# A change to a kernel

A Trainium2 kernel in Tile. Each change is traced through the code before it is run; then its result is given, and at the end why.

## The inputs

From the reference program:

~~~python
D_MODEL = 1024
BATCH = 1
SEQ = 2048
DEPTH = 1
HEAD_DIM = 64
N_HEADS_A = 8
N_KV_A = 2
N_HEADS_B = 8
N_KV_B = 2
WIDTH_A = N_HEADS_A * HEAD_DIM
WIDTH_B = N_HEADS_B * HEAD_DIM
MIX_WIDTH = WIDTH_A + WIDTH_B
Q_BLOCK = 128
WINDOW = 128
GRID_W = 64
ROPE_THETA = 10000.0
EPS = 1e-6
D_FF = ((8 * D_MODEL + 3 * 256 - 1) // (3 * 256)) * 256
IN_COLS = (N_HEADS_A + 2 * N_KV_A + N_HEADS_B + 2 * N_KV_B) * HEAD_DIM
SPLITS = tuple(int(s) for s in np.cumsum([WIDTH_A, N_KV_A * HEAD_DIM, N_KV_A * HEAD_DIM,
                                           WIDTH_B, N_KV_B * HEAD_DIM])[:])
kernel_name = "hybrid_axial_global_windowed_sink_gqa_encoder"
_drawn_inputs = setup_inputs
def setup_inputs(seed: int = 0) -> dict:
    key = jax.random.key(seed)
    ks = jax.random.split(key, 16)
    f32 = jnp.float32
    def gain(k, n):
        return 1.0 + 0.05 * jax.random.normal(k, (DEPTH, n), f32)
    def dense(k, fan_in, fan_out):
        return jax.random.normal(k, (DEPTH, fan_in, fan_out), f32) * fan_in ** -0.5
    return {
        "x": jax.random.normal(ks[0], (BATCH, SEQ, D_MODEL), f32),
        "norm_mix_pre": gain(ks[1], D_MODEL),
        "w_in": dense(ks[2], D_MODEL, IN_COLS),
        "q_norm_a": gain(ks[3], HEAD_DIM),
        "k_norm_a": gain(ks[4], HEAD_DIM),
        "sink_b": 0.5 * jax.random.normal(ks[5], (DEPTH, N_HEADS_B), f32),
        "group_norm_a": gain(ks[6], WIDTH_A),
        "group_norm_b": gain(ks[7], WIDTH_B),
        "w_out": dense(ks[8], MIX_WIDTH, D_MODEL),
        "norm_mix_post": gain(ks[9], D_MODEL),
        "norm_ffn_pre": gain(ks[10], D_MODEL),
        "w_gate": dense(ks[11], D_MODEL, D_FF),
        "w_up": dense(ks[12], D_MODEL, D_FF),
        "w_down": dense(ks[13], D_FF, D_MODEL),
        "norm_ffn_post": gain(ks[14], D_MODEL),
    }
def setup_inputs(seed=0):
    import zlib
    import numpy as np
    out = dict(_drawn_inputs(seed))
    spreads = {}
    factors = {'sink_b': 8.0}
    for name, (base, spread) in spreads.items():
        noise = np.random.default_rng([zlib.crc32(name.encode()), seed]).standard_normal(out[name].shape)
        drawn = base * np.exp(spread * noise) if base else spread * noise
        out[name] = __import__('jax').numpy.asarray(drawn.astype(out[name].dtype))
    for name, factor in factors.items():
        out[name] = (out[name] * factor).astype(out[name].dtype)
    return out
~~~

## The kernel

This version passes the check below. Parts that the changes do not touch are left out, as marked.

~~~python
from contextlib import ExitStack
import numpy as np
import concourse.bass as bass
import concourse.tile as tile
from concourse import mybir
from concourse.masks import make_identity
from concourse._compat import with_exitstack
F32 = mybir.dt.float32
F32R = mybir.dt.float32r
AF = mybir.ActivationFunctionType
ALU = mybir.AluOpType
AX = mybir.AxisListType
PSUM = bass.MemoryType.PSUM
DRAM = bass.MemoryType.DRAM
P = 128
S = 2048
D = 1024
NT = S // P
NK = D // P
HD = 64
DFF = 2816
NFF = DFF // P
CH = 512
# ... lines 24 to 28 left out
AHEAD = 3
NPH = 6
NPL = 4
LATE = 3
GAP = 400
GAP2 = 1000
RC = 3
NM = 5
LAG = AHEAD + LATE + RC + NM + 2
POOL_KT = tuple(k for k in range(NT) if k not in (7, 14, 15))
DVE_HI = (2, 6, 10)
PREP_NS = 500
# ... lines 41 to 43 left out
TAILW = 30000
EARLY = 4
EARLY_NS = 2000
KV_NS = 3500
ES_ROW = 96
B0 = 432
# ... lines 50 to 58 stand in the diff
E1 = 12
def f32(ap):
    return ap.bitcast(F32)
def r32(ap):
    return ap.bitcast(F32R)
ROWS = (slice(0, HD), slice(HD, P))
def mix(*streams):
    live = [[0.0, total, gen] for total, gen in streams]
    while live:
        s = min(live, key=lambda e: e[0] / e[1])
        try:
            s[0] += next(s[2])
        except StopIteration:
            live.remove(s)
def chain(*gens):
    for g in gens:
        yield from g
# ... lines 76 to 88 left out
def rearranged(shape, pattern, sizes):
    left, right = (axes_of(s) for s in pattern.split("->"))
# ... lines 91 to 107 left out
        self.shape, self.dtype, self.pool, self.key, self.real, self.name = tuple(shape), dtype, pool, key, real, name
        self.reads, self.writes = [], []
        self.left, self.end, self.slot = 0, 0.0, None
        self.last = {}
class View:
# ... lines 113 to 116 left out
    def __getitem__(self, idx):
        items = idx if isinstance(idx, tuple) else (idx,)
# ... lines 119 to 148 left out
    return View(root, root.shape, root.dtype, tuple((0, n) for n in root.shape), list(range(len(root.shape))), [])
# ... lines 150 to 156 left out
        self.plan, self.name, self.bufs, self.side, self.psum = plan, name, bufs, side, psum
        self.real, self.close_real, self.opened = None, None, None
        self.roots = []
    def tile(self, shape, dtype, tag=None, bufs=None, name=None):
        root = Root(shape, dtype, self, (self, tag), name=name)
        slots = self.plan.slots.setdefault(root.key, [None] * (bufs or self.bufs))
        assert len(slots) == (bufs or self.bufs)
        self.plan.queue.setdefault(root.key, []).append(root)
        self.roots.append(root)
        return view(root)
class Op:
    def __init__(self, n, eng, call, args, kw, cost):
        self.n, self.eng, self.call, self.args, self.kw, self.cost = n, eng, call, args, kw, cost
        self.deps, self.users, self.roots = set(), [], []
        self.ready, self.end = 0.0, None
class Recorder:
    def __init__(self, plan, eng, real):
        self.plan, self.eng, self.real = plan, eng, real
# ... lines 175 to 180 left out
class Plan:
    def __init__(self, layer, look=0.0):
        self.layer, self.nc, self.look = layer, layer.nc, look
        self.ops, self.slots, self.queue = [], {}, {}
# ... lines 185 to 244 left out
    def pool(self, name, bufs, side, psum):
        p = PlannedPool(self, name, bufs, side, psum)
        def opening():
            p.real, p.close_real = self.layer.real_pool(name, bufs, side, psum)
        p.opened = self.event(opening)
        def close():
            users = {o for o in self.ops if any(r.pool is p for r in o.roots)}
            self.event(lambda: p.close_real(), users)
        return p, close
# ... lines 254 to 257 left out
    def order(self):
        left, heads, ready, parked = {}, {k: 0 for k in self.queue}, {e: [] for e in (None, "PE", "ACT", "DVE", "POOL", "SP")}, {}
# ... lines 260 to 266 left out
        avail = {e: 0.0 for e in ready}
# ... lines 268 to 271 left out
        seq = []
        def slot_time(op):
            t = 0.0
            for r in op.roots:
                if r.pool is None:
                    continue
                if r.slot is not None:
                    for e, end in r.last.items():
                        if e != op.eng:
                            t = max(t, end + self.latency(e, op.eng))
                    continue
                q, f = self.queue[r.key], free[r.key]
                while heads[r.key] < len(q) and q[heads[r.key]].slot is not None:
                    heads[r.key] += 1
                if not f or (q[heads[r.key]] is not r and (len(f) == 1 or r.key[1] not in LOOSE)):
# ... lines 287 to 314 stand in the diff
                    f = free[r.key]
# ... lines 316 to 321 stand in the diff
                avail["SP"] = start + 450
                dma = max(dma, start + 1100) + op.cost
                op.end = dma
            else:
                op.end = avail[op.eng] = start + op.cost
            for r in op.roots:
                r.left -= 1
                r.end = max(r.end, op.end)
                if r.pool is not None and r.pool.psum:
# ... lines 331 to 336 stand in the diff
                left[u] -= 1
                if not left[u]:
                    lst = ready[u.eng]
                    j = len(lst)
# ... lines 341 to 346 stand in the diff
        real = lambda a: a.real() if isinstance(a, View) else a
        with self.layer.tc.manual_schedule():
            for op in self.order():
                for r in op.roots:
                    if r.pool is not None and r.real is None:
                        r.real = r.pool.real.tile(list(r.shape), r.dtype, tag=f"{r.key[1]}_{r.slot}", bufs=1, name=r.name)
                if op.eng is None:
# ... lines 354 to 356 left out
class Layer:
    def __init__(self, ctx, tc, ins, out):
        self.tc, self.nc, self.plan = tc, tc.nc, None
# ... lines 360 to 402 left out
        self.plan = self.nc = Plan(self)
    def unplanned(self):
        plan, self.plan, self.nc = self.plan, None, self.tc.nc
        plan.issue()
        for name, v in list(vars(self).items()):
            if isinstance(v, View) and v.root.pool is None:
                setattr(self, name, v.real())
            elif isinstance(v, list) and v and isinstance(v[0], View) and v[0].root.pool is None:
                setattr(self, name, [e.real() for e in v])
            elif isinstance(v, list) and v and isinstance(v[0], list):
                setattr(self, name, [[e.real() for e in w] for w in v])
    def pool(self, name, bufs=1, side="left", psum=False):
        return (self.plan.pool if self.plan else self.real_pool)(name, bufs, side, psum)
    def real_pool(self, name, bufs, side, psum):
        kw = {"space": PSUM} if psum else {}
        c = ExitStack()
        p = c.enter_context(self.tc.tile_pool(name=name, bufs=bufs, side=side, reuse_waits="tile", **kw))
        return p, c.close
    def load(self, dst, src, eng=None):
        (eng or self.nc.sync).dma_start(out=dst, in_=src)
    def bcast_row(self, dst, src):
        self.load(dst, src.partition_broadcast(P))
    def rsqrt(self, out, ssq, n, w):
        nc = self.nc
        ms = self.sm.tile([P, 16], F32, tag="ms", name="ms")
        nc.vector.tensor_scalar(ms[:, :w], ssq, 1.0 / n, EPS, op0=ALU.mult, op1=ALU.add)
        nc.gpsimd.tensor_tensor(out, ms[:, :w], self.mhalf[:, :w], op=ALU.pow)
    def bank(self, pool, tag, bufs=1):
        return pool.tile([P, 512], F32, tag=tag, bufs=bufs, name=tag)
    def mm_bank(self):
# ... lines 433 to 439 stand in the diff
        self.ps_p = ps_p
        self.wp, close_wp = self.pool("wp", 2)
        self.wq, close_wq = self.pool("wq", 1, side="right")
        self.load(self.gpre, self.i["norm_mix_pre"].rearrange("(k p) -> p k", p=P))
# ... lines 444 to 453 left out
        mix((2 * 15552, self.proj((0, 1))), (24000, self.wait(20000, self.prep(2))))
        for t in range(2, NT):
# ... lines 456 to 466 left out
            if not last:
                b += [self.bmax(t - 2)]
                if t >= 3:
                    b += [self.bfin(t - 3)]
            mix((15552, self.proj((t,))), (P1W, chain(*b)))
        close_wq()
        close_pp()
        close_kv = self.open_kv(False)
# ... lines 475 to 556 stand in the diff
    def small_consts(self):
        nc = self.nc
        gains = self.sm.tile([P, 2, HD], F32, tag="gains", bufs=1, name="gains")
        big = self.sm.tile([P, 4], F32, tag="big", bufs=1, name="big")
        for j, nm in enumerate(("q_norm_a", "k_norm_a")):
            self.bcast_row(gains[:, j], self.i[nm])
        nc.vector.tensor_tensor(gains, gains, gains, op=ALU.mult)
        nc.vector.tensor_reduce(big[:, 0:2], gains, axis=AX.X, op=ALU.max)
# ... lines 565 to 602 left out
    def load_w_in(self, k0, k1):
# ... lines 604 to 608 left out
        for k in range(k0, k1):
            for n in range(3):
                raw = self.bp.tile([P, 512], F32, tag=("pf", "ph", "pl")[n], bufs=(2, PB, PB)[n], name="wraw")
# ... lines 612 to 625 left out
    def load_x(self, t):
        if t < NT and t not in self.xts:
            if t == 1:
                x_t = self.wp.tile([P, 2, 640], F32, tag="nat", bufs=1, name="x_t")
                x_t = x_t.rearrange("p a b -> p (a b)")[:, 0:D].rearrange("p (k c) -> p k c", k=NK)
            else:
                x_t = self.wp.tile([P, NK, P], F32, tag="x", bufs=1, name="x_t")
            self.load(x_t, self.i["xt"][t])
            self.xts[t] = x_t
    def prep(self, t):
        nc, wp, sm = self.nc, self.wp, self.sm
        self.load_x(t)
        x_t = self.xts[t]
# ... lines 639 to 641 left out
        for h in range(2):
            xv = x_t[:, 4 * h:4 * h + 4]
            xh = wp.tile([P, 4, P], F32R, tag="xh", bufs=4, name="xh")
            xl = wp.tile([P, 4, P], F32R, tag="xl", bufs=4, name="xl")
# ... lines 646 to 650 left out
        T = nc.vector.tensor_tensor
# ... lines 652 to 681 left out
    def evac(self, t, pq):
# ... lines 683 to 685 left out
        kv = pq[2].rearrange("p (a b) -> p a b", a=2)
# ... lines 687 to 691 left out
        for j, hi, lo in ((0, va[:, :, HD:P], va[:, :, 0:HD]), (1, vb[:, :, 0, 0:HD], vb[:, :, 1, 0:HD])):
            src = kv[:, j, P:2 * P].rearrange("p (g d) -> p g d", g=2)
# ... lines 694 to 701 left out
    def rope(self, t):
        nc, wp, sm = self.nc, self.wp, self.sm
# ... lines 704 to 714 left out
        for grp in (1, 0):
            if grp == 0:
                nc.vector.tensor_tensor(a3, a3, f.unsqueeze(2).broadcast_to([P, 10, HD]), op=ALU.mult)
            src = nat[:, grp, :].rearrange("p (h d) -> p h d", d=HD)
# ... lines 719 to 742 left out
        for j, src in ((1, rb), (0, ra)):
# ... lines 744 to 765 left out
        for src, R in ((rb, RB), (ra, RA)):
# ... lines 767 to 779 left out
    def bmax(self, t):
        nc, bp, sm = self.nc, self.bp, self.sm
        RB = self.RB[t]
        R2 = bp.tile([ES_ROW + 2, 2, 512], F32R, tag="R2B", bufs=1, name="R2B")
        for g in range(2):
            self.load(f32(R2)[0:HD, g, :], f32(RB)[ROWS[g], g, :])
        self.R2B[t] = R2
        lo = 1 if t == 0 else 0
        hi = 2 if t == NT - 1 else 3
        n = (hi - lo) * P
        s0 = (t % 4 + lo) * P
        seg = self.K1B[t // 4]
        mx = sm.tile([P, 8], F32, tag="mx", name="mx")
        for h in range(8):
            g, p = h // 4, h % 4
            sc = self.mm_bank()
            nc.tensor.matmul(sc[:, 0:n], lhsT=RB[:, g, p * P:(p + 1) * P], rhs=seg[:, g, s0:s0 + n],
                             start=True, stop=True)
            nc.vector.tensor_tensor_reduce(out=sc[:, 0:n], in0=sc[:, 0:n], in1=self.band[:, lo * P:hi * P],
                                           op0=ALU.add, op1=ALU.max, scale=1.0, scalar=-3.0e38,
                                           accum_out=mx[:, h:h + 1])
            yield 163
        nc.vector.tensor_tensor(mx, mx, self.sink_b, op=ALU.max)
        yield MX_NS
        tp = self.mm_bank()
        nc.tensor.transpose(out=tp[0:8, 0:P], in_=mx, identity=self.ident)
        mr = bp.tile([8, P], F32R, tag="mr", bufs=1, name="mr")
        nc.scalar.activation(mr, tp[0:8, 0:P], AF.Copy, scale=-1.0)
        es = bp.tile([8, P], F32, tag="es", bufs=1, name="es")
        nc.scalar.activation(es, f32(mr), AF.Exp, bias=self.sink_c)
        eh = bp.tile([8, 2, P], F32R, tag="eh", bufs=1, name="eh")
        nc.scalar.activation(eh[:, 0, :], es, AF.Copy)
        nc.vector.tensor_tensor(eh[:, 1, :], es, f32(eh)[:, 0, :], op=ALU.subtract)
        self.load(f32(R2)[HD:HD + 1].rearrange("o g (p c) -> o (g p) c", p=4), f32(mr))
        for j in range(2):
            self.load(f32(R2)[ES_ROW + j:ES_ROW + j + 1].rearrange("o g (p c) -> o (g p) c", p=4), f32(eh)[:, j, :])
        yield 109
    def battn(self, t):
# ... lines 818 to 825 left out
        for u in range(len(units) + BLAG):
# ... lines 827 to 844 left out
            if u >= BLAG:
# ... lines 846 to 850 left out
                V = self.VB[kb % self.NR]
# ... lines 852 to 861 left out
    def brec(self, t):
        oT, cmp, rb = self.bend[t]
        self.recip(cmp, self.RDB[t])
        self.spread(rb, self.RDB[t])
        yield 100
    def bfin(self, t):
        oT, cmp, rb = self.bend.pop(t)
        self.nc.vector.tensor_tensor(oT, oT, rb, op=ALU.mult)
        self.load(self.OB[t], oT)
        yield 100
    def open_kv(self, general):
        self.shifted = general
        self.ps_a, self.close_pa = self.pool("ps_a", psum=True, side="right")
        self.stream = self.attn()
        self.unit = 0
        self.kv, close_kv = self.pool("kv", 2, side="right")
# ... lines 878 to 880 left out
        self.V = ap.tile([P, NT, 2, 192], F32R, tag="V", bufs=1, name="V")
# ... lines 882 to 885 left out
        return close_kv
    def load_kv(self, q):
        if q in self.kv_done:
            return
        self.kv_done.add(q)
        ts = slice(4 * q, 4 * q + 4)
        self.load(f32(self.K1)[:, ts], self.K1D[q].rearrange("t p g c -> p t g c"))
# ... lines 893 to 899 stand in the diff
                self.load(f32(RA[g]), self.QA[t][:, g, :])
            mx = sm.tile([P, 8, 4], F32, tag="mx4", name="mx4")
            for h in range(8):
                g, p = h // 4, h % 4
                for q in range(4):
                    sc = self.mm_bank()
                    nc.tensor.matmul(sc.rearrange("p (t c) -> p t c", t=4), lhsT=RA[g][:, p * P:(p + 1) * P],
                                     rhs=self.K1[:, 4 * q:4 * q + 4, g, :], start=True, stop=True)
                    nc.vector.tensor_reduce(mx[:, h, q:q + 1], sc, axis=AX.X, op=ALU.max)
            m1 = sm.tile([P, 8], F32, tag="mx", name="m1")
# ... lines 910 to 921 stand in the diff
            return
# ... lines 923 to 932 stand in the diff
        self.ns += 1
        if t == 0:
            return self.bank(self.ps_a, "ow") if self.ns % 2 == 0 else self.mm_bank()
        return self.bank(self.ps_a, "a1") if self.ns % 4 == 0 else self.mm_bank()
    def xy_banks(self, t):
        if t == 0:
            return [self.bank(self.ps_a, "a1"), self.bank(self.ps_a, "a2")]
        r = []
        for _ in range(2):
# ... lines 942 to 944 left out
    def take(self, stop):
        while self.unit < stop:
            try:
                c = next(self.stream)
            except StopIteration:
                return
            yield c
# ... lines 952 to 958 left out
    def spread(self, rb, scratch):
        for g in range(2):
            src = scratch[8 * g:8 * g + 8].rearrange("(o c) x -> o (c x)", o=1)
# ... lines 962 to 966 left out
    def attn(self):
        nc = self.nc
        units = [(t, g, kt) for t in range(NT) for g in range(2) for kt in range(NT)]
        pend, acc, XY, out, later, norm = {}, {}, {}, {}, {}, {}
        for u in range(len(units) + AHEAD + LATE + 6):
            self.unit = u
            if u < len(units):
                t, g, kt = units[u]
                if g == 0 and kt == 8:
                    self.qt.pop(t - 1, None)
                    self.load_q(t + 1)
# ... lines 978 to 983 stand in the diff
                nc.tensor.matmul(sc, lhsT=self.K2[ROWS[g], kt, :], rhs=R1[ROWS[g], g, :], start=False,
                                 stop=not self.shifted)
                if self.shifted:
                    nc.tensor.matmul(sc, lhsT=self.ones_row, rhs=self.sh_row[t][:, g, :], start=False, stop=True)
                nc.scalar.activation(sc, sc, AF.Exp, scale=self.up_s if self.shifted else 1.0)
                ph = self.kv.tile([P, 512], F32R, tag="pha", bufs=NPH, name="pha")
                pl = self.kv.tile([P, 512], F32R, tag="pla", bufs=NPL, name="pla")
                if kt in DVE_HI:
# ... lines 992 to 1006 left out
            if 0 <= u - AHEAD < len(units):
                t, g, kt = units[u - AHEAD]
                ph, pl = pend.pop(u - AHEAD)
                f, l = kt == 0, kt == NT - 1
                if f:
                    XY[t, g] = self.xy_banks(t)
                X, Y = XY[t, g]
                nc.tensor.matmul(X, lhsT=self.V[:, kt, g, 0:P], rhs=ph, start=f, stop=l)
                nc.tensor.matmul(Y, lhsT=self.V[:, kt, g, HD:192], rhs=pl, start=f, stop=False)
                if kt not in POOL_KT:
# ... lines 1017 to 1024 stand in the diff
                    nc.vector.tensor_tensor(oa[ROWS[g]], X[0:HD], oa[ROWS[g]], op=ALU.add)
                    later[u + LATE] = t, g
                yield 432
            if u in later:
                t, g = later.pop(u)
# ... lines 1030 to 1037 stand in the diff
                nc.tensor.matmul(Y, lhsT=self.z1, rhs=al, start=False, stop=True)
                if t < NT - 1:
                    self.den_row(den, Y, cmp, g)
                else:
                    nc.scalar.activation(den[ROWS[g]], Y[HD:P], AF.Copy)
                nc.vector.tensor_tensor(oa[ROWS[g]], Y[0:HD], oa[ROWS[g]], op=ALU.add)
                if g == 1:
                    norm[u + (RC if t < NT - 1 else 1)] = t, 0
                yield 432
            if u in norm:
                t, j = norm.pop(u)
                oa, den, cmp = out[t]
                if t == NT - 1:
                    self.normalize(oa, den, j)
                    done = j == 3
                    norm[u + 1] = t, j + 1
                elif j == 0:
                    self.recip(cmp, self.RDA[t])
                    self.spread(den, self.RDA[t])
                    done = False
                    norm[u + NM] = t, 1
                else:
                    nc.vector.tensor_tensor(oa, oa, den, op=ALU.mult)
                    done = True
                if done:
                    norm.pop(u + 1, None)
                    self.fin[t] = oa
    def load_w_out(self):
        nc, op = self.nc, self.op
# ... lines 1067 to 1073 stand in the diff
            nc.scalar.activation(self.wo_hi[:, j], raw, AF.Copy, scale=self.gg[:, j:j + 1])
            nc.vector.scalar_tensor_tensor(self.wo_lo[:, j], raw, self.gg[:, j:j + 1], f32(self.wo_hi[:, j]),
                                           op0=ALU.mult, op1=ALU.subtract)
    def outproj(self, t):
        nc, op, sm = self.nc, self.op, self.sm
        ob = op.tile([P, 512], F32, tag="ob", bufs=1, name="ob")
        self.load(ob, self.OB[t])
        gs = self.bank(self.ps_a, "ow")
# ... lines 1082 to 1100 left out
        mix_ = op.tile([P, D], F32, tag="mix", bufs=1, name="mix")
        for n in range(2):
            cs = slice(n * 512, (n + 1) * 512)
            for j in range(2):
                h_, l_ = hl[j]
                ps = self.bank(self.ps_a, "ow")
                for p in range(4):
# ... lines 1108 to 1112 left out
                    yield 216
                    nc.tensor.matmul(ps, lhsT=l_[:, pc], rhs=self.wo_hi[:, k, cs], start=False, stop=(p == 3))
                    yield 216
                yield GAP2
                if j == 0:
                    nc.scalar.activation(mix_[:, cs], ps, AF.Copy, scale=rg[:, 0:1])
                else:
                    nc.vector.scalar_tensor_tensor(mix_[:, cs], ps, rg[:, 2:3], mix_[:, cs],
# ... lines 1121 to 1129 stand in the diff
        m_t = tile()
        self.load(m_t, self.MX[t])
        x_t = tile()
        self.load(x_t, self.i["x"][t * P:(t + 1) * P, :])
        xt = tile()
        s2 = sm.tile([P, 2], F32, tag="s2", name="s2")
        r2 = sm.tile([P, 2], F32, tag="r2", name="r2")
# ... lines 1137 to 1141 left out
        nc.vector.tensor_tensor(x_t, x_t, m_t, op=ALU.add)
        self.load(self.X2[t], x_t)
        yield PREP_NS
        nc.scalar.activation(xt, x_t, AF.Square, accum_out=s2[:, 1:2])
# ... lines 1146 to 1165 left out
        T = nc.gpsimd.tensor_tensor
        T(ov[:, 0], xv[:, 0], ov[:, 0], op=ALU.subtract)
        T(xv[:, 0], xv[:, 1], xv[:, 0], op=ALU.subtract)
        yield PREP_NS
        T(xv[:, 1], xv[:, 1], ov[:, 0], op=ALU.subtract)
        T(ov[:, 1], xv[:, 1], ov[:, 1], op=ALU.subtract)
        self.load(self.XB[c][q][:, 1:3], xv)
        self.load(self.XB[c][q][:, 3:5], ov)
        yield PREP_NS
# ... lines 1175 to 1183 stand in the diff
            for q in range(2):
                self.load(st[:, q], (self.XA, self.XB)[b][c][2 * h + q][:, s])
            cs = slice(2 * h * P, (2 * h + 2) * P)
            hi = xh[:, :, cs].rearrange("p k (q c) -> p q k c", q=2)
            lo = xl[:, :, cs].rearrange("p k (q c) -> p q k c", q=2)
            for q in range(2):
                nc.scalar.activation(hi[:, q], st[:, q], AF.Copy)
# ... lines 1191 to 1262 stand in the diff
            self.load(self.AC[c][j][:, p - 1], src)
    def gu_bank(self):
        self.ngu += 1
        return self.bank(self.ps_g, "gu", 5) if self.ngu % 8 < 5 else self.bank(self.ps_h, "gv", 3)
    NJ = NFF // 2
    B_SRC = {1: (0, 0), 2: (1, 0), 3: (1, 1)}
    def wd_quarter(self, j, r, n):
        st = self.fd.tile([P, CH], F32, tag="wdr", bufs=4, name="wdr")
        f = 2 * j + r
        self.load(st, self.i["w_down"][f * P:(f + 1) * P, n * CH:(n + 1) * CH])
        return st
    def wd_combo(self, p, j):
        nc, fd = self.nc, self.fd
# ... lines 1276 to 1282 stand in the diff
            nc.gpsimd.tensor_tensor(src, self.wd_quarter(j, 1, 1), src, op=ALU.subtract)
        elif p == 4:
            src = self.T[j]
            nc.gpsimd.tensor_tensor(src, src, self.wd_quarter(j, 1, 0), op=ALU.subtract)
# ... lines 1287 to 1294 stand in the diff
    def a_combo(self, p, c, j):
        nc, fd = self.nc, self.fd
        st = fd.tile([P, CH], F32, tag="ar", bufs=3, name="ar")
        self.load(st, self.AC[c][j][:, p - 1])
        ah = fd.tile([P, CH], F32R, tag="ah", bufs=4, name="ah")
        al = fd.tile([P, CH], F32R, tag="al", bufs=4, name="al")
        nc.scalar.activation(ah, st, AF.Copy)
        nc.vector.tensor_tensor(al, st, f32(ah), op=ALU.subtract)
        return ah, al
    def down_product(self, p, c, W, last=False):
# ... lines 1305 to 1308 left out
        for j1 in ends:
            ops = []
            for j in range(j0, j1):
                if (p, j) not in W:
                    W[p, j] = self.wd_combo(p, j)
                ops.append((j, *self.a_combo(p, c, j), *W[p, j]))
            for i in range(4):
                ts = slice(i * P, (i + 1) * P)
                for j, ah, al, wh, wl in ops:
                    nc.tensor.matmul(acc[i], lhsT=ah[:, ts], rhs=wh, start=(j == 0), stop=False)
                    nc.tensor.matmul(acc[i], lhsT=ah[:, ts], rhs=wl, start=False, stop=False)
                    nc.tensor.matmul(acc[i], lhsT=al[:, ts], rhs=wh, start=False, stop=(j == self.NJ - 1))
            j0 = j1
# ... lines 1322 to 1329 stand in the diff
                acc = self.down_product(p, c, W)
                p1, p5, u2, u4 = C[c]
                for i in range(4):
                    a = acc[i]
                    if p == 1:
                        nc.scalar.activation(p1[:, i], a, AF.Copy)
                    elif p == 5:
# ... lines 1337 to 1345 left out
            W = {}
        for c in range(2):
            p1, c22, c21, u4 = C[c]
# ... lines 1349 to 1351 left out
            for i in range(4):
                self.finish(8 * c + 4 + i, c21[:, i], c22[:, i])
        W = {}
        for c in range(2):
            p1, c22, c21, u4 = C[c]
            acc = self.down_product(2, c, W, last=(c == 1))
            for i in range(4):
                V(p1[:, i], acc[i], p1[:, i], op=ALU.add)
# ... lines 1360 to 1366 stand in the diff
        r = sm.tile([P, 1], F32, tag="fr", name="fr")
        for n, y in enumerate((y0, y1)):
            junk = fd.tile([P, CH], F32, tag="junk", bufs=1, name="junkf")
            nc.scalar.activation(junk, y, AF.Square, accum_out=sq[:, n:n + 1])
        nc.vector.tensor_tensor(s1, sq[:, 0:1], sq[:, 1:2], op=ALU.add)
        self.rsqrt(r, s1, D, 1)
        for n, y in enumerate((y0, y1)):
# ... lines 1374 to 1415 left out
~~~

## The check

Each version is built for the chip and then run in the instruction-level simulator with its race detector on. The run must end, and the outputs must be finite and agree with the reference within bounds. A version can fail by a data race, a semaphore race, a deadlock, NaN or inf, wrong values, a read of memory that it has not written, or a refusal by the build. The simulator fills memory that was never written with NaN and refuses most reads of bytes that still belong to an earlier tile. Tile gives a tile its slot at its first write; tiles of one tag take their slots in the order in which the code first writes them, while other ready work may be reordered; a deadlock over slots is found when the kernel is built.

## Change 1, to the kernel above

~~~diff
--- before.py
+++ after.py
@@ -50,9 +50,12 @@
 BLAG = 2
 PB = 2
 GU_ORDER = (1, 6, 2, 7, 5, 4, 3)
-FX_P = (1, 6)
-W_BUFS = 5
-WD_BUFS = 18
+FX_P = ((1, 6), (4, 3))
+N_EARLY = 3
+START = ((0, 1), (0, 6), (1, 1)) + tuple((0, p) for p in GU_ORDER[2:]) + tuple((1, p) for p in GU_ORDER[1:])
+W_BUFS = 4
+WD_L = 13
+WD_R = 3
 TAIL = 3
 XR = 3
 E0 = 3
@@ -287,28 +290,35 @@
                     return None
                 t = max(t, min(f)[0])
             return t
-        total = len(self.ops)
-        while len(seq) < total:
-            best = None
-            for e, lst in ready.items():
-                pick, first = None, None
-                n = 0
-                for op in lst:
-                    s = slot_time(op)
-                    if s is None:
-                        continue
-                    s = max(avail[e] if e else 0.0, op.ready, s)
-                    if first is None or s < first:
-                        first = s
-                    n += 1
-                    if pick is None or s + 1e-9 < pick[0] and pick[0] > avail[e] + self.look:
-                        pick = (s, op)
-                    if n >= 40:
-                        break
-                if pick and (best is None or pick[0] < best[0]):
-                    best = pick
-            assert best, "no instruction can go"
-            start, op = best
+        picks, stale, short = {}, set(ready), {e: set() for e in ready}
+        def when(op):
+            s = slot_time(op)
+            return None if s is None else max(avail[op.eng] if op.eng else 0.0, op.ready, s)
+        def choose(e):
+            pick, n = None, 0
+            short[e] = set()
+            for op in ready[e]:
+                s = when(op)
+                if s is None:
+                    short[e].update(r.key for r in op.roots if r.pool is not None and r.slot is None)
+                    continue
+                n += 1
+                if pick is None or s + 1e-9 < pick[0] and pick[0] > avail[e] + self.look:
+                    pick = (s, op)
+                if n >= 40 or pick[0] <= avail[e] + self.look:
+                    break
+            return pick
+        while len(seq) < len(self.ops):
+            for e in stale:
+                picks[e] = choose(e)
+            stale = set()
+            live = [p for p in picks.values() if p]
+            assert live, "no instruction can go"
+            start, op = min(live, key=lambda p: p[0])
+            if when(op) != start:
+                stale.add(op.eng)
+                continue
+            stale.add(op.eng)
             ready[op.eng].remove(op)
             for r in op.roots:
                 if r.pool is not None and r.slot is None:
@@ -316,6 +326,7 @@
                     pick = min(f)
                     f.remove(pick)
                     r.slot = pick[1]
+                    stale.update(e for e in ready if r.key in short[e])
             if op.eng is None:
                 op.end = start
             elif op.eng == "SP":
@@ -331,6 +342,7 @@
                     r.last[op.eng] = op.end
                 if not r.left and r.pool is not None:
                     free[r.key].append((r.end + 300, r.slot))
+                    stale.update(e for e in ready if r.key in short[e])
             seq.append(op)
             for u in op.users:
                 u.ready = max(u.ready, op.end + self.latency(op.eng, u.eng))
@@ -341,6 +353,7 @@
                     while j and lst[j - 1].n > u.n:
                         j -= 1
                     lst.insert(j, u)
+                    stale.add(u.eng)
         self.makespan = max(avail.values())
         return seq
     def issue(self):
@@ -433,7 +446,7 @@
         return self.bank(self.ps, "mm", 3)
     def run(self):
         self.planned()
-        self.sm, close_sm = self.pool("smp", 3)
+        self.sm, close_sm = self.pool("small", 3)
         self.ps, close_ps = self.pool("ps", psum=True)
         self.bp, close_b = self.pool("bp", 2)
         ps_p, close_pp = self.pool("ps_p", psum=True, side="right")
@@ -475,82 +488,95 @@
         self.load_kv(0)
         mix((9000, chain(self.battn(NT - 4), self.heads(NT - 1), self.brec(NT - 4))),
             (9000, self.wait(EARLY_NS, self.take(EARLY))))
-        self.load_kv(NT // 4 - 1)
         close_wp()
-        self.ap, close_a = self.pool("ap", 2, side="right")
-        tail = chain(*(g for t in range(NT - 3, NT) for g in (self.bmax(t), self.bfin(t - 1), self.battn(t), self.brec(t))),
-                     self.bfin(NT - 1))
-        mix((TAILW, tail), (36000, self.take(32 + LAG)))
+        tail = chain(self.stage_tail_b())
+        mix((TAILW, tail), (36000, self.take(16 + AHEAD)))
         close_b()
-        self.rest(close_a, close_kv, close_ps, close_sm)
+        close_out = self.open_out()
+        for _ in self.take(32 + LAG):
+            pass
+        self.rest(close_kv, close_ps, close_out, close_sm)
         reg = self.tc.nc.values_load(self.flag[0:1, 0:1], min_val=0, max_val=1)
         with self.tc.If(reg > 0):
             self.general()
+    def stage_tail_b(self):
+        for t in range(NT - 3, NT):
+            yield from self.bmax(t)
+            yield from self.bfin(t - 1)
+            yield from self.battn(t)
+            yield from self.brec(t)
+        yield from self.bfin(NT - 1)
     def general(self):
         self.sm, close_sm = self.pool("small", 3)
         self.ps, close_ps = self.pool("ps", psum=True)
+        close_out = self.open_out()
         close_kv = self.open_kv(True)
         for q in range(NT // 4):
             self.load_kv(q)
-        self.ap, close_a = self.pool("ap", 2, side="right")
         self.shifts()
         for _ in self.take(32 + LAG):
             pass
-        self.rest(close_a, close_kv, close_ps, close_sm)
-    def rest(self, close_a, close_kv, close_ps, close_sm):
+        self.rest(close_kv, close_ps, close_out, close_sm)
+    def open_out(self):
+        self.fst, close_fst = self.pool("fst")
         self.op, close_op = self.pool("op", 2)
         self.load_w_out()
-        self.ffn_consts(self.op)
+        self.gpost = self.fst.tile([P, D], F32, tag="gp", bufs=1, name="gpost")
+        self.bcast_row(self.gpost, self.i["norm_mix_post"])
+        return close_fst, close_op
+    def rest(self, close_kv, close_ps, close_out, close_sm):
+        close_fst, close_op = close_out
         early = {E0 + (i * E1) // 8: i for i in range(8)}
         for t in range(1, NT):
             side = [self.outproj(t - 1)]
             if t in early:
-                side.append(self.ffn_prep(early[t], lambda: self.op.tile([P, D], F32, tag="xr", bufs=XR, name="xr"),
-                                          lambda: self.bank(self.ps_a, "ow")))
+                side.append(self.ffn_prep(early[t], self.st, lambda: self.bank(self.ps_a, "ow")))
             mix((33000, self.take(32 * t + 32 + LAG)), (11300 + 9 * GAP + 4 * GAP2 + 8 * PREP_NS * (len(side) - 1), chain(*side)))
         for _ in self.take(1 << 30):
             pass
-        close_a()
         close_kv()
         close_ps()
-        for _ in self.outproj(NT - 1):
-            pass
-        close_op()
-        self.close_pa()
-        close_sm()
-        if self.plan:
-            self.unplanned()
-        self.sm, close_sm = self.pool("small", 3)
         self.wg = self.i["w_gate"].rearrange("(k p) n -> p k n", p=P)
         self.wu = self.i["w_up"].rearrange("(k p) n -> p k n", p=P)
         self.fx, close_fx = self.pool("fx", side="right")
         self.ps_g, close_g = self.pool("ps_g", psum=True)
-        self.ngu = 0
+        self.ngu, self.fl = 0, None
+        for _ in self.outproj(NT - 1):
+            pass
+        NJ = NFF // 2
+        X0 = {}
+        start = self.gate_up(0, 0, X0, START)
+        for _ in range(4 * N_EARLY):
+            next(start)
+        close_op()
+        self.close_pa()
         self.fl, close_fl = self.pool("fl")
         self.ps_h, close_h = self.pool("ps_h", psum=True, side="right")
-        self.ffn_consts(self.fl)
-        NJ = NFF // 2
-        for c in range(2):
-            X = {}
-            def sweep(c=c, X=X):
-                for j in range(NJ):
-                    yield from self.gate_up(c, j, X, j == 0)
-            if c == 0:
-                prep = chain(*(self.ffn_prep(t, self.st, self.gu_bank) for t in range(8, NT)))
-                mix((NJ * 56 * 648, sweep()), (8 * 9 * PREP_NS, self.wait(3000, prep)))
-            else:
-                for _ in sweep():
-                    pass
+        def sweep0():
+            yield from start
+            for j in range(1, NJ):
+                yield from self.gate_up(0, j, X0)
+        prep = chain(*(self.ffn_prep(t, self.st, self.gu_bank) for t in range(8, NT)))
+        mix((NJ * 56 * 648, sweep0()), (8 * 9 * PREP_NS, self.wait(3000, prep)))
+        X = {}
+        for j in range(NJ):
+            for _ in self.gate_up(1, j, X):
+                pass
         close_fl()
-        close_fx()
-        self.fd, close_fd = self.pool("fd", side="right")
-        self.gfp = self.fd.tile([P, D], F32, tag="gfp", bufs=1, name="gfp")
+        self.fd, close_fd = self.pool("fd")
+        self.fr, close_fr = None, None
+        self.close_fx = close_fx
+        self.gfp = self.fst.tile([P, D], F32, tag="gp", bufs=1, name="gfp")
         self.bcast_row(self.gfp, self.i["norm_ffn_post"])
         self.down()
+        self.close_fr()
         close_fd()
         close_h()
         close_g()
+        close_fst()
         close_sm()
+        if self.plan:
+            self.unplanned()
     def wait(self, ns, gen):
         yield ns
         yield from gen
@@ -893,7 +919,7 @@
         self.load(f32(self.K2)[:, ts], self.K2D[q].rearrange("t p c -> p t c"))
         self.load(f32(self.V)[:, ts], self.VD[q].rearrange("t p g c -> p t g c"))
     def shifts(self):
-        nc, ap, sm = self.nc, self.ap, self.sm
+        nc, sm = self.nc, self.sm
         for t in range(NT):
             RA = [self.kv.tile([P, 512], F32R, tag="pha", bufs=NPH, name="RAs") for g in range(2)]
             for g in range(2):
@@ -910,12 +936,11 @@
             nc.vector.tensor_reduce(m1, mx, axis=AX.X, op=ALU.max)
             tp = self.mm_bank()
             nc.tensor.transpose(out=tp[0:8, 0:P], in_=m1, identity=self.ident)
-            mr = self.ap.tile([8, P], F32R, tag="mrs", bufs=1, name="mrs")
+            mr = self.kv.tile([8, P], F32R, tag="mrs", bufs=1, name="mrs")
             nc.scalar.activation(mr, tp[0:8, 0:P], AF.Copy, scale=-1.0)
             self.load(self.SH[t], f32(mr))
         self.sh_row = {}
-        self.load_shift(0)
-        self.ones_row = ap.tile([1, P], F32R, tag="ones_row", bufs=1, name="ones_row")
+        self.ones_row = self.kv.tile([1, P], F32R, tag="ones_row", bufs=1, name="ones_row")
         nc.vector.memset(f32(self.ones_row), 1.0)
     def load_q(self, t):
         if t >= NT or t in self.qt:
@@ -923,10 +948,8 @@
         R1 = self.kv.tile([P, 2, 512], F32R, tag="R1", name="R1")
         self.load(f32(R1), self.QA[t])
         self.qt[t] = R1
-        if t > 0 and self.shifted:
-            self.load_shift(t)
     def load_shift(self, t):
-        self.sh_row[t] = self.ap.tile([1, 2, 512], F32R, tag="shr", name="shr")
+        self.sh_row[t] = self.kv.tile([1, 2, 512], F32R, tag="shr", bufs=1, name="shr")
         self.load(f32(self.sh_row[t]).rearrange("o g (p c) -> o (g p) c", p=4),
                   self.SH[t].rearrange("(o h) c -> o h c", o=1))
     def s_bank(self, t):
@@ -978,6 +1001,8 @@
                 if t == g == 0 and kt % 4 == 0 and kt < 8:
                     self.load_kv(kt // 4)
                     self.load_kv(kt // 4 + 1)
+                if self.shifted and g == kt == 0:
+                    self.load_shift(t)
                 R1 = self.qt[t]
                 sc = self.s_bank(t)
                 nc.tensor.matmul(sc, lhsT=self.K1[:, kt, g, :], rhs=R1[:, g, :], start=True, stop=False)
@@ -1017,8 +1042,10 @@
                     nc.tensor.matmul(Y, lhsT=self.z1, rhs=ph, start=False, stop=False)
                 if l:
                     if g == 0:
-                        out[t] = (self.ap.tile([P, 512], F32, tag="oa", bufs=2, name="oa"),
-                                  self.ap.tile([P, 512], F32, tag="dena", bufs=1, name="dena"),
+                        first = t == 0 and not self.shifted
+                        pool = self.kv if first else self.op
+                        out[t] = (pool.tile([P, 512], F32, tag="oa", bufs=1 if first else 2, name="oa"),
+                                  pool.tile([P, 512], F32, tag="dena", bufs=1, name="dena"),
                                   self.sm.tile([16, HD], F32, tag="cmp", bufs=2, name="cmpa"))
                     oa = out[t][0]
                     nc.scalar.activation(oa[ROWS[g]], X[HD:P], AF.Copy)
@@ -1030,8 +1057,8 @@
                 oa, den, cmp = out[t]
                 X, Y = XY.pop((t, g))
                 a = acc.pop((t, g))
-                ah = self.ap.tile([P, 512], F32R, tag="aha", bufs=1, name="aha")
-                al = self.ap.tile([P, 512], F32R, tag="ala", bufs=1, name="ala")
+                ah = self.kv.tile([P, 512], F32R, tag="aha", bufs=1, name="aha")
+                al = self.kv.tile([P, 512], F32R, tag="ala", bufs=1, name="ala")
                 nc.scalar.activation(ah, a, AF.Copy)
                 nc.vector.tensor_tensor(al, a, f32(ah), op=ALU.subtract)
                 nc.tensor.matmul(Y, lhsT=self.z1, rhs=ah, start=False, stop=False)
@@ -1067,7 +1094,7 @@
         self.wo_hi = op.tile([P, 8, D], F32R, tag="wo_hi", bufs=1, name="wo_hi")
         self.wo_lo = op.tile([P, 8, D], F32R, tag="wo_lo", bufs=1, name="wo_lo")
         for j in range(8):
-            raw = op.tile([P, D], F32, tag="xr", bufs=XR, name="woraw")
+            raw = self.st()
             for h in range(2):
                 r0 = 512 * (j // 4) + 256 * h + HD * (j % 4)
                 self.load(raw[ROWS[h]], self.i["w_out"][r0:r0 + HD])
@@ -1121,9 +1148,6 @@
                                                    op0=ALU.mult, op1=ALU.add)
                 yield GAP
         self.load(self.MX[t], mix_)
-    def ffn_consts(self, pool):
-        self.gpost = pool.tile([P, D], F32, tag="gpost", bufs=1, name="gpost")
-        self.bcast_row(self.gpost, self.i["norm_mix_post"])
     def ffn_prep(self, t, tile, bank):
         nc, sm = self.nc, self.sm
         c, q, late = t // 8, t % 4, t % 8 >= 4
@@ -1175,9 +1199,9 @@
     X_SRC = {1: (0, 0), 2: (0, 1), 3: (1, 0), 7: (1, 1), 6: (1, 2), 5: (1, 3), 4: (1, 4)}
     def x_combo(self, c, p):
         nc = self.nc
-        pool = self.fx if p in FX_P else self.fl
-        xh = pool.tile([P, 4, CH], F32R, tag=f"xh{p}", bufs=1, name=f"xh{p}")
-        xl = pool.tile([P, 4, CH], F32R, tag=f"xl{p}", bufs=1, name=f"xl{p}")
+        pool, n = (self.fx, 2) if p in FX_P[c] else (self.fl, 5)
+        xh = pool.tile([P, 4, CH], F32R, tag="xh", bufs=n, name="xh")
+        xl = pool.tile([P, 4, CH], F32R, tag="xl", bufs=n, name="xl")
         b, s = self.X_SRC[p]
         for h in range(2):
             st = self.st().rearrange("p (q k c) -> p q k c", q=2, k=4)
@@ -1191,72 +1215,79 @@
                 nc.vector.tensor_tensor(lo[:, q], st[:, q], f32(hi[:, q]), op=ALU.subtract)
         return xh, xl
     def st(self):
-        return self.fl.tile([P, D], F32, tag="st", bufs=4, name="st")
+        return self.fst.tile([P, D], F32, tag="st", bufs=4, name="st")
     def w_load(self, w, j):
-        nc, fx = self.nc, self.fx
-        raw = fx.tile([P, NK, 2 * P], F32, tag="wraw", bufs=2, name="wraw")
+        raw = self.fx.tile([P, NK, 2 * P], F32, tag="wraw", bufs=2, name="wraw")
         self.load(raw, w[:, :, 2 * P * j:2 * P * (j + 1)])
         A = {(r, s): raw[:, 4 * s:4 * s + 4, r * P:(r + 1) * P] for r in (0, 1) for s in (0, 1)}
-        S = {i: fx.tile([P, 4, P], F32, tag=f"s{i}", bufs=1, name=f"s{i}") for i in range(1, 5)}
-        self.sums(nc.gpsimd, S, A[0, 0], A[0, 1], A[1, 0], A[1, 1])
-        return {1: A[0, 0], 2: A[0, 1], 3: S[4], 4: A[1, 1], 5: S[1], 6: S[2], 7: S[3]}
+        return A, {1: A[0, 0], 2: A[0, 1], 4: A[1, 1]}
+    def w_combo(self, A, ops, p):
+        if p not in ops:
+            S = {i: self.fx.tile([P, 4, P], F32, tag=f"s{i}", bufs=1, name=f"s{i}") for i in range(1, 5)}
+            self.sums(self.nc.gpsimd, S, A[0, 0], A[0, 1], A[1, 0], A[1, 1])
+            ops.update({3: S[4], 5: S[1], 6: S[2], 7: S[3]})
+        return ops[p]
     def sums(self, eng, S, a11, a12, a21, a22):
         eng.tensor_tensor(S[1], a21, a22, op=ALU.add)
         eng.tensor_tensor(S[2], S[1], a11, op=ALU.subtract)
         eng.tensor_tensor(S[3], a11, a21, op=ALU.subtract)
         eng.tensor_tensor(S[4], a12, S[2], op=ALU.subtract)
-    def gate_up(self, c, j, X, fresh):
+    def gate_up(self, c, j, X, order=tuple((u, p) for u in (0, 1) for p in GU_ORDER)):
         nc, fx = self.nc, self.fx
-        gate = {}
-        for u, w in enumerate((self.wg, self.wu)):
-            ops = self.w_load(w, j)
-            o = {}
-            def sb(name, bufs):
-                return fx.tile([P, CH], F32, tag=f"{name}{u}", bufs=bufs, name=name)
-            def done(key, src):
+        gate, half = {}, {}
+        for u, p in order:
+            if u not in half:
+                half[u] = {}, *self.w_load((self.wg, self.wu)[u], j)
+            o, A, ops = half[u]
+            def sb(name):
+                return fx.tile([P, CH], F32, tag=f"{name}{u}", bufs=2 - u, name=name)
+            def done(key):
+                src = o[key]
                 if u == 0:
-                    nc.scalar.activation(o[key], src, AF.Silu)
-                    gate[key] = o[key]
+                    nc.scalar.activation(src, src, AF.Silu)
+                    gate[key] = src
                 else:
                     eng = nc.vector if key in ("11", "12") else nc.gpsimd
                     eng.tensor_tensor(gate[key], gate[key], src, op=ALU.mult)
-            for p in GU_ORDER:
-                if fresh and u == 0:
-                    X[p] = self.x_combo(c, p)
-                xh, xl = X[p]
-                wh = fx.tile([P, 4, P], F32R, tag="wh", bufs=W_BUFS, name="wh")
-                wl = fx.tile([P, 4, P], F32R, tag="wl", bufs=W_BUFS, name="wl")
-                nc.scalar.activation(wh, ops[p], AF.Copy)
-                nc.vector.tensor_tensor(wl, ops[p], f32(wh), op=ALU.subtract)
-                ps = self.gu_bank()
-                for k in range(4):
-                    nc.tensor.matmul(ps, lhsT=wh[:, k, :], rhs=xh[:, k, :], start=(k == 0), stop=False)
-                    nc.tensor.matmul(ps, lhsT=wh[:, k, :], rhs=xl[:, k, :], start=False, stop=False)
-                    nc.tensor.matmul(ps, lhsT=wl[:, k, :], rhs=xh[:, k, :], start=False, stop=(k == 3))
-                    yield 648
-                if p == 1:
-                    o["11"] = sb("c11", 2 - u)
-                    nc.scalar.activation(o["11"], ps, AF.Copy)
-                elif p == 6:
-                    o["12"] = sb("c12", 2 - u)
-                    nc.vector.tensor_tensor(o["12"], ps, o["11"], op=ALU.add)
-                elif p == 7:
-                    o["21"] = sb("c21", 2 - u)
-                    nc.vector.tensor_tensor(o["21"], ps, o["12"], op=ALU.add)
-                elif p == 5:
-                    o["22"] = sb("c22", 2 - u)
-                    nc.vector.tensor_tensor(o["22"], ps, o["21"], op=ALU.add)
-                    nc.vector.tensor_tensor(o["12"], ps, o["12"], op=ALU.add)
-                    done("22", o["22"])
-                elif p == 4:
-                    nc.vector.tensor_tensor(o["21"], o["21"], ps, op=ALU.subtract)
-                    done("21", o["21"])
-                elif p == 3:
-                    nc.vector.tensor_tensor(o["12"], ps, o["12"], op=ALU.add)
-                    done("12", o["12"])
-                elif p == 2:
-                    nc.vector.tensor_tensor(o["11"], ps, o["11"], op=ALU.add)
-                    done("11", o["11"])
+            if p not in X:
+                X[p] = self.x_combo(c, p)
+            xh, xl = X[p]
+            w = self.w_combo(A, ops, p)
+            wh = fx.tile([P, 4, P], F32R, tag="wh", bufs=W_BUFS, name="wh")
+            wl = fx.tile([P, 4, P], F32R, tag="wl", bufs=W_BUFS, name="wl")
+            nc.scalar.activation(wh, w, AF.Copy)
+            nc.vector.tensor_tensor(wl, w, f32(wh), op=ALU.subtract)
+            ps = self.gu_bank()
+            for k in range(4):
+                nc.tensor.matmul(ps, lhsT=wh[:, k, :], rhs=xh[:, k, :], start=(k == 0), stop=False)
+                nc.tensor.matmul(ps, lhsT=wh[:, k, :], rhs=xl[:, k, :], start=False, stop=False)
+                nc.tensor.matmul(ps, lhsT=wl[:, k, :], rhs=xh[:, k, :], start=False, stop=(k == 3))
+                yield 648
+            V = nc.vector.tensor_tensor
+            if p == 1:
+                o["11"] = sb("c11")
+                nc.scalar.activation(o["11"], ps, AF.Copy)
+            elif p == 6:
+                o["12"] = sb("c12")
+                V(o["12"], ps, o["11"], op=ALU.add)
+            elif p == 7:
+                o["21"] = sb("c21")
+                V(o["21"], ps, o["12"], op=ALU.add)
+            elif p == 5:
+                o["22"] = sb("c22")
+                V(o["22"], ps, o["21"], op=ALU.add)
+                V(o["12"], ps, o["12"], op=ALU.add)
+                done("22")
+            elif p == 4:
+                V(o["21"], o["21"], ps, op=ALU.subtract)
+                done("21")
+            elif p == 3:
+                V(o["12"], ps, o["12"], op=ALU.add)
+                done("12")
+            elif p == 2:
+                V(o["11"], ps, o["11"], op=ALU.add)
+                done("11")
+        o = half[1][0]
         S = dict(zip((1, 2, 3, 4), (o["11"], o["12"], o["21"], o["22"])))
         self.sums(nc.gpsimd, S, gate["11"], gate["21"], gate["12"], gate["22"])
         for p, src in ((1, gate["11"]), (2, gate["21"]), (3, S[4]), (4, gate["22"]), (5, S[1]), (6, S[2]), (7, S[3])):
@@ -1276,7 +1307,7 @@
         if p in self.B_SRC:
             src = self.wd_quarter(j, *self.B_SRC[p])
         elif p == 5:
-            src = self.T[j] = fd.tile([P, CH], F32, tag=f"T{j}", bufs=1, name=f"T{j}")
+            src = self.T[j] = self.fr.tile([P, CH], F32, tag=f"T{j}", bufs=1, name=f"T{j}")
             nc.gpsimd.tensor_tensor(src, self.wd_quarter(j, 0, 1), self.wd_quarter(j, 0, 0), op=ALU.subtract)
         elif p == 6:
             src = self.T[j]
@@ -1287,8 +1318,10 @@
         else:
             src, b = self.wd_quarter(j, 1, 1), self.wd_quarter(j, 0, 1)
             nc.gpsimd.tensor_tensor(src, src, b, op=ALU.subtract)
-        wh = fd.tile([P, CH], F32R, tag="wdh", bufs=WD_BUFS, name="wdh")
-        wl = fd.tile([P, CH], F32R, tag="wdl", bufs=WD_BUFS, name="wdl")
+        pool, n = (fd, WD_L) if self.nwd % (WD_L + WD_R) < WD_L else (self.fr, WD_R)
+        self.nwd += 1
+        wh = pool.tile([P, CH], F32R, tag="wdh", bufs=n, name="wdh")
+        wl = pool.tile([P, CH], F32R, tag="wdl", bufs=n, name="wdl")
         nc.scalar.activation(wh, src, AF.Copy)
         nc.vector.tensor_tensor(wl, src, f32(wh), op=ALU.subtract)
         return wh, wl
@@ -1322,8 +1355,10 @@
         return acc
     def down(self):
         nc, fd = self.nc, self.fd
-        self.T, W = {}, {}
-        C = [[fd.tile([P, 4, CH], F32, tag=f"C{c}{i}", bufs=1, name=f"C{c}{i}") for i in range(4)] for c in range(2)]
+        self.T, W, self.nwd = {}, {}, 0
+        self.close_fx()
+        self.fr, self.close_fr = self.pool("fr", side="right")
+        C = [[self.fr.tile([P, 4, CH], F32, tag=f"C{c}{i}", bufs=1, name=f"C{c}{i}") for i in range(4)] for c in range(2)]
         V = nc.vector.tensor_tensor
         for p in (1, 5, 6, 7, 4):
             for c in range(2):
@@ -1360,7 +1395,7 @@
                 self.finish(8 * c + i, p1[:, i], u4[:, i])
     def finish(self, t, y0, y1):
         nc, fd, sm = self.nc, self.fd, self.sm
-        x_t = fd.tile([P, D], F32, tag="x2", bufs=2, name="x2f")
+        x_t = self.st()
         self.load(x_t, self.X2[t])
         sq = sm.tile([P, 2], F32, tag="fsq", name="fsq")
         s1 = sm.tile([P, 1], F32, tag="fs1", name="fs1")
~~~

### Trace

1. Hunks in diff order.
 - Constants: `FX_P` becomes one pair per half, and `N_EARLY = 3` and `START` are new. `W_BUFS` goes 5 to 4, and `WD_BUFS` 18 becomes `WD_L`/`WD_R` 13+3.
 - `order`: the pick loop is cached through `picks`, `stale` and `short`.
 - `run`: pool "smp" is renamed "small". The line `self.load_kv(NT // 4 - 1)` goes, pool `ap` goes, and `open_out` comes after `close_b()`.
 - `rest`: `ps_g` and `fx` open while `op` and `ps_a` are live, three products run early, and `unplanned()` moves to the end.
 - `shifts`/`load_q`/`load_shift`: tiles move to `kv`, `shr` gets one slot, and its load moves into `attn`.
 - `attn`: `oa`/`dena` come from `kv` (first tile) or `op`; `aha`/`ala` come from `kv`.
 - FFN: `st` moves to `fst`; X tiles get the shared tags "xh"/"xl"; `gate_up` follows an order list.
 - `down`: pool `fr`, split W slots. `finish` uses `st`.

2. Pick cache: can it act on a stale choice? A slot assignment or release marks the engines listed in `short`, a new ready op marks its own engine, and `if when(op) != start` rechecks the winner. An op delayed by another engine's `r.last` therefore re-enters `choose`. An optimistic pick costs a retry; a retry that returns the same time would pass the recheck. Only schedule quality is at stake, since `left` still governs readiness.

3. Early products: `next(start)` runs 12 times, and each product yields four times. The call stops at the third product's `k=3`, so `gu_bank` has run for `ngu` 1, 2, 3, all below 5 mod 8: three `ps_g` banks and no use of `ps_h`, which is not yet open. Is X in `fl` touched? Order (0,1), (0,6), (1,1) needs X[1] and X[6], both in `FX_P[0]`, hence `fx`. The fourth product (0,2) takes `fl`, opened before `sweep0` resumes.
 PSUM: "mm" had three banks, and real tiles are requested only when an op first needs them (`if r.pool is not None and r.real is None`). `close_ps()` comes before `ps_g` opens, so its five "gu" banks fit where the three of "mm" and the two of "oo" stood. The fourth product's matmul reads an `fl` tile, whose pool opens after `close_pa()` in the code. How events are ordered lies in left-out lines.

4. `gate_up` values. With `START`, S for u=0 is made at (0,6) and last read at (0,3); S for u=1 is made at (1,6), after it, so one slot per `s{i}` serves. `wraw` has two slots and two halves are live. `done` for u=1 first runs at p=2, when all four `gate` keys exist. `half[1][0]` is u=1's `o`, as the sums need. For c=1, products 1, 6, 2, 7, 5 go to `fl` (5 slots) and 4, 3 to `fx` (2 slots), each waiting on a c=0 tile whose last read is earlier in the code. Nothing circular shows.

5. W in `down`: indices mod 16 below 13 go to `fd`, the others to `fr`. Any 11 consecutive indices contain at most 11 of the `fd` kind and 3 of the `fr` kind, against 13 and 3 slots. Each pass's tiles are dead in the code before the next pass's are made, so code order is executable.

6. Space in `down`. `fd`: 52 (wdh/wdl) + 8 + 6 + 16 + 2 = 84 KiB. `fr`: 64 + 22 + 12 = 98 KiB. `fst`: 20 KiB. That is 202 KiB, or 206848 bytes. The earlier `fd` was 72+8+6+16+2+22+64+4+8 = 202 KiB as well. The Trainium skill puts the usable part at about 208 KiB per partition. The "small" pool now carries its early tags too (`gains` 512 bytes, `cmp` 512, `mx` 96 and others). The permanent constants are in left-out lines, so the total cannot be formed; a refusal cannot be read off here.

7. `oa` for t=0: at u=18, u−AHEAD = 15 is (0,0,15), so `out[0]` is made while `op` does not yet exist. `first` selects `kv`, which exists. `take(16 + AHEAD)` stops once `unit` is 19, and the remaining t=0 work follows `open_out`. For t≥1 `op` exists. `fin[15]` lies in `op`, so `close_kv()` before `outproj(NT - 1)` does not free it.

8. `shr` with one slot: loaded at (t,0,0), last read at (t,1,15), then the next load. `SH` is filled by `shifts()` before the units run. Safe.

9. The removed `self.load_kv(NT // 4 - 1)`: this was `load_kv(3)`, filling K1, K2 and V for key tiles 12 to 15. Which other line fills them in the planned path?
 - `self.load_kv(0)` in `run`: q=0.
 - In `attn`, `if t == g == 0 and kt % 4 == 0 and kt < 8:` holds at kt=0 (loads 0 and 1) and at kt=4 (loads 1 and 2). At kt=8 and 12, `kt < 8` is false.
 - `general` loads all four, but only inside its If, after its own `open_kv(True)`.
 - `stage_tail_b` contains only `bmax`, `bfin`, `battn` and `brec`.
 So q=3 has no printed loader after the change.

10. Could a left-out line supply it? The lines of `run` from `close_kv = self.open_kv(False)` to `self.load_kv(0)` are contiguous, so nothing hides there. `open_kv` has a few lines left out, but it runs before `heads(NT - 1)`, which is still in the following mix; the removed call stood after that mix, where tile 15's heads are finished. No printed line points to another loader.

11. Following the reader: unit u=12 is (0,0,12). It issues `nc.tensor.matmul(sc, lhsT=self.K1[:, kt, g, :], ...)` with kt=12, then `self.K2[ROWS[g], kt, :]`, and at u=15 `self.V[:, 12, g, 0:P]`. `take(16 + AHEAD)` reaches these during the tail mix. The dependency tracker orders a read after a write, but no write exists for those bytes, so there is no wait. The memory is right-side SBUF, where `wq` stood until `close_wq()`; the bytes are either another tile's or NaN fill. This happens on every schedule, for every query tile.

12. Weighing: the missing q=3 load is certain and is met at the 13th unit of global attention, while the total of the FFN pools stays unknown. The expected failure is a read of K1 tiles 12 to 15 that this tile never received; NaN in the scores would be the next form of the same fault, and a space refusal at build is the lesser alternative.

Verdict before the run: it reads memory that it has not written, or goes out of bounds (chance of passing: 6 in 100).

### Result

The version read memory that it had not written, or went out of bounds.

~~~text
RuntimeError: Attempt to read data for sbuf tensor K1_4850 (id: 706) accessed memory that's potentially conflicting with
  - w_hi_328 (line 365, id: 42)
~~~

## Trying a fix

Steps 9 and 11 found this fault. The message's `K1_4850` is the tile whose key tiles 12 to 15 lose their loader with `self.load_kv(NT // 4 - 1)`; `w_hi_328` is the earlier tile on those bytes. The load has to return after `heads(NT - 1)`.

~~~diff
--- before.py
+++ after.py
@@ -489,4 +489,5 @@
         mix((9000, chain(self.battn(NT - 4), self.heads(NT - 1), self.brec(NT - 4))),
             (9000, self.wait(EARLY_NS, self.take(EARLY))))
+        self.load_kv(NT // 4 - 1)
         close_wp()
         tail = chain(self.stage_tail_b())
~~~

With q=3 loaded after the mix that holds `heads(NT - 1)`, all 16 key tiles of `K1`, `K2` and `V` are written before unit 12 reads them, as in the passing kernel. No tile is added, so no space total moves, and the failing version had already been built. The remaining risk is a fault in the reordered FFN or the split pools that the first read hid, or a slot order shifted by the new loads. Chance of passing: 87 in 100.

The patched version passed the check.

The run confirms that the missing q=3 load was the fault; the patched version was not run on a chip. The patch cures it: tiles 12 to 15 are written again before their first read. It gives up one line of the change, the removed call, and keeps the rest. The guard in `attn` could instead admit kt=8, which is reached after `heads(NT - 1)` in the code.

## Why change 1 failed

The deciding rule comes from the code: every q must have a loader before its first read. Before the change, `self.load_kv(NT // 4 - 1)` protected unit 12, although the guard in `attn` stopped short of the last quarter. With no write there is nothing for the reader to wait for. On a chip the scores would be computed from leftover bytes, so the result would be harmed (not run).

The trace in hindsight. The forecast was right. Steps 9 to 11 decided it. Step 11 left open whether the bytes were another tile's or NaN fill; the message settles it as another tile's. Its placement of K1 where `wq` stood rests on left-out lines, since no printed line shows which pool holds `w_hi`. Step 6 left the space total open and step 3 the order of pool events; the patched version keeps those lines and passed, so neither was a fault in the build or the simulator. Step 10 relied on the left-out lines of `open_kv` holding no other loader of q=3, and the two results fit that.

To carry over. When a change removes one call of a loader that fills a buffer in parts, list every remaining call with its argument and check that each part that is read is still loaded before its first read.
